# A change to a kernel

A Trainium2 kernel in Tile. Each change is traced through the code before it is run; then its result is given, and at the end why.

## The inputs

From the reference program:

~~~python
D_MODEL = 1024
BATCH = 1
SEQ = 1024
DEPTH = 1
DEC_BATCH = 8
DEC_SEQ = 8
PAST_LEN = 1024
PAGE_SIZE = 128
N_META = 16
ATTN_HEADS = 4
HEAD_DIM = 64
V_DIM = 2 * HEAD_DIM
ATTN_WIDTH = ATTN_HEADS * V_DIM
CONV_WIDTH = D_MODEL - ATTN_WIDTH
QK_COLS = ATTN_HEADS * 2 * HEAD_DIM
IN_COLS = 2 * QK_COLS + ATTN_WIDTH + 3 * CONV_WIDTH
CONV_K = 3
D_FF = 2816
Q_BLOCK = 128
RMS_EPS = 1e-6
SUBLN_EPS = 1e-5
NEG_INF = -1e30
kernel_name = "hymba_diffattn_shortconv_macaron_step"
_drawn_inputs = setup_inputs
def setup_inputs(seed: int = 0) -> dict:
    key = jax.random.key(seed)
    ks = jax.random.split(key, 32)
    n_pages = PAST_LEN // PAGE_SIZE
    n_used = DEC_BATCH * n_pages
    n_pool = n_used + n_used // 4
    f32 = jnp.float32
    def nrm(k, shape, scale):
        return jax.random.normal(k, shape, f32) * scale
    def gain(k):
        return 1.0 + nrm(k, (DEPTH, D_MODEL), 0.05)
    page_table = jax.random.permutation(ks[0], n_pool)[:n_used].reshape(DEC_BATCH, n_pages).astype(jnp.int32)
    return {
        "x_prompt": nrm(ks[1], (BATCH, SEQ, D_MODEL), 1.0),
        "x_sample": nrm(ks[2], (DEC_BATCH, DEC_SEQ, D_MODEL), 1.0),
        "cache_k": nrm(ks[3], (DEPTH, n_pool, PAGE_SIZE, ATTN_HEADS, 2, HEAD_DIM), 1.0),
        "cache_v": nrm(ks[4], (DEPTH, n_pool, PAGE_SIZE, ATTN_HEADS, V_DIM), 1.0),
        "state_conv": nrm(ks[5], (DEPTH, DEC_BATCH, CONV_K - 1, CONV_WIDTH), 1.0),
        "page_table": page_table,
        "meta_tokens": nrm(ks[6], (N_META, D_MODEL), 1.0),
        "ffn1_pre_g": gain(ks[7]),
        "ffn1_w_gate": nrm(ks[8], (DEPTH, D_MODEL, D_FF), D_MODEL ** -0.5),
        "ffn1_w_up": nrm(ks[9], (DEPTH, D_MODEL, D_FF), D_MODEL ** -0.5),
        "ffn1_w_down": nrm(ks[10], (DEPTH, D_FF, D_MODEL), D_FF ** -0.5),
        "ffn1_post_g": gain(ks[11]),
        "mix_pre_g": gain(ks[12]),
        "w_in": nrm(ks[13], (DEPTH, D_MODEL, IN_COLS), D_MODEL ** -0.5),
        "lambda_q1": nrm(ks[14], (DEPTH, HEAD_DIM), 0.1),
        "lambda_k1": nrm(ks[15], (DEPTH, HEAD_DIM), 0.1),
        "lambda_q2": nrm(ks[16], (DEPTH, HEAD_DIM), 0.1),
        "lambda_k2": nrm(ks[17], (DEPTH, HEAD_DIM), 0.1),
        "subln_g": 1.0 + nrm(ks[18], (DEPTH, V_DIM), 0.05),
        "conv_w": nrm(ks[19], (DEPTH, CONV_K, CONV_WIDTH), CONV_K ** -0.5),
        "w_out": nrm(ks[20], (DEPTH, D_MODEL, D_MODEL), D_MODEL ** -0.5),
        "mix_post_g": gain(ks[21]),
        "ffn2_pre_g": gain(ks[22]),
        "ffn2_w_gate": nrm(ks[23], (DEPTH, D_MODEL, D_FF), D_MODEL ** -0.5),
        "ffn2_w_up": nrm(ks[24], (DEPTH, D_MODEL, D_FF), D_MODEL ** -0.5),
        "ffn2_w_down": nrm(ks[25], (DEPTH, D_FF, D_MODEL), D_FF ** -0.5),
        "ffn2_post_g": gain(ks[26]),
    }
def setup_inputs(seed=0):
    import zlib
    import numpy as np
    out = dict(_drawn_inputs(seed))
    spreads = {}
    factors = {'lambda_q1': 8.0, 'subln_g': 2.692, 'ffn2_post_g': 3.556}
    for name, (base, spread) in spreads.items():
        noise = np.random.default_rng([zlib.crc32(name.encode()), seed]).standard_normal(out[name].shape)
        drawn = base * np.exp(spread * noise) if base else spread * noise
        out[name] = __import__('jax').numpy.asarray(drawn.astype(out[name].dtype))
    for name, factor in factors.items():
        out[name] = (out[name] * factor).astype(out[name].dtype)
    return out
~~~

## The kernel

This version passes the check below. Parts that the changes do not touch are left out, as marked.

~~~python
import math
from contextlib import ExitStack, nullcontext
import concourse.bass as bass
import concourse.tile as tile
from concourse import mybir
from concourse._compat import with_exitstack
F32 = mybir.dt.float32
F32R = mybir.dt.float32r
I32 = mybir.dt.int32
AF = mybir.ActivationFunctionType
ALU = mybir.AluOpType
AX = mybir.AxisListType
P = 128
D = 1024
C = D // P
N_META, SEQ = 16, 1024
TP = N_META + SEQ
DB, DT = 8, 8
TS = DB * DT
T = TP + TS
G = 276
HT = 2 * G
# ... lines 23 to 29 stand in the diff
NQ = 512
PAIRS = [(0, 1), (4, 5), (2, 3), (6, 7), (8, 9), (10, 11),
         (16, 20), (17, 21), (12, 13), (18, 22), (19, 23), (14, 15)]
K_ID, K_MASK, K_MNEW, K_E, K_SEL, K_SGN = 0, 128, 640, 960, 1024, 1088
K_W = 1090
@with_exitstack
def hybrid_step(ctx: ExitStack, tc: tile.TileContext, ins, outs, n_pool):
    nc = tc.nc
    pool = lambda name, bufs, space=None: ctx.enter_context(
        tc.tile_pool(name=name, bufs=bufs, **({"space": space} if space else {})))
# ... lines 40 to 42 left out
    dram = pool("dram", 1, bass.MemoryType.DRAM)
    sync, act, dve, gp = nc.sync, nc.scalar, nc.vector, nc.gpsimd
    uid = [0]
    def nm(s):
        uid[0] += 1
        return f"{s}_{uid[0]}"
    f32 = lambda ap: ap.bitcast(F32)
    def enter_psum(**banks):
        entered = []
        for tag, n in banks.items():
            guard = tc.tile_pool(name=f"ps_{tag}", bufs=1, space=bass.MemoryType.PSUM, reuse_waits="tile")
            entered.append((tag, n, guard, guard.__enter__()))
        return [g for _, _, g, _ in entered], {tag: (p, n) for tag, n, _, p in entered}
# ... lines 56 to 58 left out
    FFN_BANKS = {"mm": 6, "st": 2}
    MIX_BANKS = {"qk": 3, "fl": 1, "po": 2, "sa": 2}
    ps_guard, psum = enter_psum(**FFN_BANKS)
    def bank(tag):
        p, n = psum[tag]
        return p.tile([P, 512], F32, tag=tag, name=nm(tag), bufs=n)
    W = mem.tile([P, 7168], F32R, name="W")
    WR = mem.tile([P, 2560], F32, name="WR")
    wset = W.rearrange("p (j h n) -> p j h n", j=7, h=2)
    wraw = WR[:, :2048].rearrange("p (q n) -> p q n", q=4)
    lay = {}
    def enter_layout():
        guard = tc.tile_pool(name="layout", bufs=1, reuse_waits="tile")
        m = guard.__enter__()
        X = [m.tile([P, 15456], F32R, tag=f"X{p}", name=nm("X")) for p in range(2)]
        Y = [m.tile([P, C * HT], F32, tag=f"Y{p}", name=nm("Y")) for p in range(2)]
        lay.update(guard=guard, pool=m, X=X, Y=Y,
                   x14=[x.rearrange("p (j k t) -> p j k t", j=14, k=4) for x in X],
                   xs=[x.rearrange("p (s h t) -> p s h t", s=14, h=2) for x in X],
# ... lines 78 to 87 stand in the diff
    gp.memset(onesD, 1.0 / D)
    misc = const.tile([P, 13], F32, name="misc")
    pt = const.tile([1, DB * NPG], I32, name="pt")
    G_F1PRE, G_F1POST, G_MPRE, G_MPOST, G_F2PRE, G_F2POST = range(6)
    eps_r = const.tile([P, 1], F32, name="eps_r")
    dve.memset(eps_r, RMS_EPS)
# ... lines 94 to 96 left out
    lr = const.tile([P, 2], F32, name="lr")
    sgn = const.tile([P, 1], F32, name="sgn")
    ls = const.tile([P, 2], F32, name="ls")
    def other_constants():
        sync.dma_start(misc, ins["misc"])
        sync.dma_start(pt, ins["page_table"])
# ... lines 103 to 108 stand in the diff
    hid = [[dram.tile([P, HT], F32, name=f"hid{f}_{p}") for p in range(2)] for f in range(NF)]
    q_spill = [dram.tile([P, T], F32, name=f"q_spill{h}") for h in range(H)]
    k_spill = [dram.tile([P, T], F32, name=f"k_spill{h}") for h in range(H)]
    v_spill = dram.tile([H, P, 9, DV], F32, name="v_spill")
    o_spill = [dram.tile([P, T], F32, name=f"o_spill{k}") for k in range(H)]
    c_spill = [dram.tile([P, T], F32, name=f"c_spill{k}") for k in range(4)]
    last_pe, last_dma = [None], [None]
    def dma(dst, src):
        got = sync.dma_start(dst, src)
        last_dma[0] = got.ins
        return got
    def in_turn(f, *args):
        if last_pe[0] is None:
            return f(*args)
        with tc.issue_after(last_pe[0]):
            return f(*args)
    def three(ps, lh, ll, rh, rl, first, last, **kw):
        nc.tensor.matmul(ps, lh, rh, start=first, stop=False, **kw)
        nc.tensor.matmul(ps, lh, rl, start=False, stop=False, **kw)
        last_pe[0] = nc.tensor.matmul(ps, ll, rh, start=False, stop=last, **kw).ins
    def halves(hi, lo, raw, on):
        act.activation(hi, raw, AF.Copy)
        on.tensor_tensor(lo, raw, f32(hi), op=ALU.subtract)
    def temp(tag, n=G, bufs=1):
        return lay["pool"].tile([P, n], F32, tag=tag, name=nm(tag), bufs=bufs)
    def small_tile(tag, shape, bufs=3):
        return small.tile(shape, F32, tag=tag, name=nm(tag), bufs=bufs)
    tables = [None]
    def log_exp():
        if tables[0] == "log_exp":
            return nullcontext()
        tables[0] = "log_exp"
        load = act.preload_act_table_set("natural_log_exp_and_others")
        return tc.issue_after(tc.keep_in_program_order(load).ins)
    def rsqrt(r, ss_ps, q, eps_t, eps):
        with log_exp():
            act.activation(q, ss_ps, AF.Ln, bias=eps_t)
        act.activation(r, q, AF.Exp, scale=-0.5)
        act.activation(q, r, AF.Square, scale=0.5 ** 0.5)
        dve.scalar_tensor_tensor(q, ss_ps, eps, q, op0=ALU.add, op1=ALU.mult)
        dve.scalar_tensor_tensor(r, q, 1.5, r, op0=ALU.subtract, op1=ALU.mult, reverse0=True)
    def mean_r(r, ss):
        for g in range(2):
# ... lines 152 to 205 stand in the diff
        a11, a12, a22, a21 = [wraw[:, q, :] for q in range(4)]
        a3 = WR[:, 2048:2560]
        if n == 0:
            dve.tensor_tensor(a3, a11, a21, op=ALU.add)
        elif n == 1:
            dve.tensor_tensor(a21, a21, a22, op=ALU.add)
        elif n == 2:
            dve.tensor_tensor(a11, a11, a21, op=ALU.add)
        elif n == 5:
            dve.tensor_tensor(a12, a12, a11, op=ALU.add)
        halves(wset[:, n, 0, :], wset[:, n, 1, :], (a11, a21, a11, a12, a3, a12, a22)[n], dve)
    STEPS = [("a", J_P1), ("b", J_Q5), ("a", J_Q6), ("c", J_P2), ("a", J_Q7), ("b", J_P3), ("a", J_Q4)]
    def product(ps, p, j, first):
        x14 = lay["x14"][p]
        for k in range(4):
# ... lines 221 to 231 stand in the diff
            weights_of(src(order[0]))
# ... lines 233 to 241 stand in the diff
                tag, j = STEPS[n]
                first = tag not in banks
                if first:
                    banks[tag] = bank("mm")[:, :G]
                in_turn(product, banks[tag], p, j, first)
                use(n, banks[tag])
            def last(step=step, change=change):
                step(6)
                if change:
                    weights_piece(6)
                    order.pop(0)
                    if order:
                        weights_of(src(order[0]))
            for n in range(6):
                step(n)
                if n == 0 and pending:
# ... lines 258 to 270 stand in the diff
                t = temp(("n1", "n5", "u")[n], bufs=2 if n == 0 else 1)
                act.activation(t, ps, AF.Copy)
                setattr(self, ("n1", "n5", "u")[n], t)
            elif n == 3:
                dve.tensor_tensor(self.n1, ps, self.n1, op=ALU.add)
                self.c11(self.n1)
            elif n == 4:
                dve.scalar_tensor_tensor(self.n5, ps, -1.0, self.n5, op0=ALU.mult, op1=ALU.subtract)
                self.c22(self.n5)
            elif n == 5:
                dve.tensor_tensor(self.u, ps, self.u, op=ALU.add)
                self.c12(self.u)
            else:
                self.c21(ps)
        def c11(self, t):
            pass
        c12 = c22 = c11
    def times_r(t, p, g, on):
        on.tensor_tensor(t, t, lay["R"][p][:, g * G:g * G + G], op=ALU.mult)
# ... lines 290 to 324 stand in the diff
            for i in range(n):
                s = slice(i * 256 + dd * P, i * 256 + dd * P + P)
                t = slice(g * G, g * G + G)
# ... lines 328 to 341 stand in the diff
            todo = [(p, i, f) for p in range(2) for i, f in enumerate(blocks[b + 1])]
            w = wt.pop(n)
            for p in range(2):
                for dd in range(2):
                    for g in range(2):
                        ps = in_turn(sums, p, w, dd, g, b)
                        y = yv[p][:, 2 * q + dd, g * G:g * G + G]
                        if b == 0:
                            act.activation(y, ps, AF.Copy)
                        else:
                            dve.tensor_tensor(y, y, ps, op=ALU.add)
                m = max(2 * q + p - 2, 0), max(2 * q + p - 1, 0)
# ... lines 354 to 459 stand in the diff
            dma(ident, ins["consts"][:, K_ID:K_ID + P])
        v = Y[1][:, 1152 * (h % 2):][:, :1152].rearrange("p (j e) -> p j e", j=9)
        for j0, j1, n in ((0, 4, P), (4, 8, P), (8, 9, 80)):
            ps = bank("st")
            for j in range(j0, j1):
                nc.tensor.transpose(ps[:n, (j - j0) * P:(j - j0 + 1) * P], x[:, j * P:j * P + n], ident)
            act.activation(v[:n, j0:j1, :], ps[:n, :(j1 - j0) * P].rearrange("p (j e) -> p j e", j=j1 - j0), AF.Copy)
        dma(v_spill[h, :, 0:8, :], v[:, 0:8, :])
        dma(v_spill[h, :80, 8, :], v[:80, 8, :])
    cu = Y[0][:, 0:1106]
    cy = [Y[0][:, 1106 + 1104 * n:][:, :1104] for n in range(2)]
    cs = [Y[0][:, 3314 + 80 * n:][:, :80].rearrange("p (b q) -> p b q", b=DB) for n in range(2)]
    rr = [Y[1][:, HT * p:HT * p + HT] for p in range(2)]
    co = [Y[1][:, 2208 + HT * n:][:, :HT] for n in range(4)]
    def conv_ready(j):
        taps = [misc[:, j * 3 + t:j * 3 + t + 1] for t in range(3)]
        y, us = cy[j % 2], cs[j % 2]
        dve.tensor_scalar(y[:, :TP], cu[:, 0:TP], taps[0], None, op0=ALU.mult)
        for t in (1, 2):
            dve.scalar_tensor_tensor(y[:, :TP], cu[:, t:TP + t], taps[t], y[:, :TP], op0=ALU.mult, op1=ALU.add)
        dma(us[:, :, 0:2], ins["state"][j])
        v3 = lambda ap: ap.rearrange("p (b q) -> p b q", b=DB)
        gp.tensor_copy(us[:, :, 2:10], v3(cu[:, 2 + TP:2 + T]))
        yy = v3(y[:, TP:T])
        dve.tensor_scalar(yy, us[:, :, 0:8], taps[0], None, op0=ALU.mult)
        for t in (1, 2):
            dve.scalar_tensor_tensor(yy, us[:, :, t:t + 8], taps[t], yy, op0=ALU.mult, op1=ALU.add)
        for p in range(2):
            gp.tensor_tensor(y[:, p * HT:p * HT + HT], y[:, p * HT:p * HT + HT], lay["R"][p], op=ALU.mult)
        dma(outs["conv_p"][j], cu[:, TP:TP + 2])
        dma(outs["conv_s"][j], us[:, :, 8:10])
    class Product(Parts):
        def __init__(self, j, p):
            self.j, self.p = j, p
        def into(self, g):
            return cu[:, 2 + self.p * HT + g * G:][:, :G]
        def c12(self, t):
            if (self.j, self.p) == (0, 0):
                gp.memset(cu[:, 0:2], 0.0)
                for i in range(2):
                    gp.tensor_tensor(rr[i], lay["R"][i], lay["R"][i], op=ALU.mult)
            dve.tensor_tensor(t, t, self.n5, op=ALU.mult)
            gp.tensor_tensor(self.into(1), t, rr[self.p][:, G:], op=ALU.mult)
        def c21(self, ps):
            dve.scalar_tensor_tensor(self.n1, ps, -1.0, self.n1, op0=ALU.mult, op1=ALU.mult)
            gp.tensor_tensor(self.into(0), self.n1, rr[self.p][:, :G], op=ALU.mult)
            if self.p == 1:
                conv_ready(self.j)
    class Gated(Parts):
        def __init__(self, j, p):
            self.j, self.p = j, p
            self.o = [co[2 * p], co[2 * p + 1]]
        def put(self, n, g, t):
            y = cy[n][:, self.p * HT + g * G:][:, :G]
            gp.tensor_tensor(self.o[n][:, g * G:g * G + G], t, y, op=ALU.mult)
        def c11(self, t):
            self.put(0, 0, t)
        def c22(self, t):
            self.put(1, 1, t)
        def c12(self, t):
            self.put(0, 1, t)
        def c21(self, ps):
            dve.scalar_tensor_tensor(self.o[1][:, :G], ps, -1.0, cy[1][:, self.p * HT:][:, :G], op0=ALU.mult, op1=ALU.mult)
            for n in range(2):
                dma(c_spill[self.j + n][:, self.p * HT:self.p * HT + HT], self.o[n])
    def mixer_unit(u, p):
# ... lines 526 to 532 stand in the diff
    mix_guard = tc.tile_pool(name="mix", bufs=1, reuse_waits="tile")
    mix = mix_guard.__enter__()
    def ring(name, n, w, dt=F32):
        return [mix.tile([P, w], dt, tag=f"{name}{x}", name=nm(name)) for x in range(n)]
    kpages, vpages = ring("kp", 8, 512), ring("vp", 8, 512)
# ... lines 538 to 543 left out
    ks = ring("ks", 1, 320)[0].rearrange("p (h k) -> p h k", h=H)
# ... lines 545 to 554 left out
    gp.memset(onesV, 1.0 / DV)
# ... lines 556 to 560 left out
    dma(cst, ins["consts"])
    def load_qk(h):
        ql, kl, qh, kh = Q[h % 2]
        for lo, hi, src in ((ql, qh, q_spill[h]), (kl, kh, k_spill[h])):
            dma(f32(lo), src[:, :TP])
            halves(hi, lo, f32(lo), dve)
    def load_v(h):
        dma(vbuf[h % 2][:, 0:8, :], v_spill[h, :, 0:8, :])
        dma(vbuf[h % 2][:N_META, 8, :], v_spill[h, :N_META, 8, :])
    load_qk(0)
    load_v(0)
    def mixer_constants():
        lamv, lt = of(tq, "t").rearrange("p (n d) -> p n d", n=4), of(tq, "t")[:, :128].rearrange("p (n d) -> p n d", n=2)
        dma(lamv, ins["lams"].to_broadcast([P, 4, DH]))
        dve.tensor_tensor(lt, lamv[:, 0::2, :], lamv[:, 1::2, :], op=ALU.mult)
        dve.tensor_reduce(ls, lt, op=ALU.add, axis=AX.X)
        act.activation(ls, ls, AF.Exp)
        dve.memset(lr[:, 0:1], 1.0)
        dve.scalar_tensor_tensor(lr[:, 1:2], ls[:, 1:2], -LAMBDA_INIT, ls[:, 0:1], op0=ALU.add, op1=ALU.subtract)
        dve.scalar_tensor_tensor(sgn, cst[:, K_SGN + 1:K_SGN + 2], lr[:, 1:2], cst[:, K_SGN:K_SGN + 1],
                                 op0=ALU.mult, op1=ALU.add)
    mixer_constants()
    def sample_inputs():
        gp.memset(qs_t, 0.0)
        for h in range(H):
            t = of(tq, "t")[:, :TS]
            dma(t, q_spill[h][:, TP:T])
            for m in range(2):
                r = slice(m * DH, (m + 1) * DH)
# ... lines 590 to 594 left out
    def sub_norm(po, ps, n, dst):
        sq, r, q, o = [of(tq, "t")[:, :n] for _ in range(4)]
        act.activation(sq, po, AF.Square)
        nc.tensor.matmul(ps, onesV, sq, start=True, stop=True)
# ... lines 599 to 601 left out
    def prompt_jobs(h):
# ... lines 603 to 605 left out
        def scores(qi):
            rows = N_META if qi == 0 else P
# ... lines 608 to 633 left out
        def weights(got):
            rows, nk, npc, p, mx = got
# ... lines 636 to 647 left out
        def flip(aw, qi):
            rows = N_META if qi == 0 else P
# ... lines 650 to 741 left out
    def sample_gather(pair):
        ps = bank("sa")
        for h in range(H):
            last_pe[0] = nc.tensor.matmul(ps[:, h * 16:h * 16 + 16], s_ob[:, h * DV:(h + 1) * DV],
                                          cst[:, K_SEL + 16 * h:K_SEL + 16 * h + 16], start=True, stop=True).ins
# ... lines 747 to 755 left out
    def stage(kind, *at):
        in_turn({"s": sample_scores, "w": sample_weights, "v": sample_values, "g": sample_gather}[kind], *at)
# ... lines 758 to 762 left out
    for p_ in range(last_pair):
        turns += [("v", p_, 0), ("g", p_ - 1) if p_ else None, ("s", p_ + 1, 0), ("v", p_, 1), None, ("s", p_ + 1, 1),
                  ("w", p_ + 1)]
    turns += [("v", last_pair, 0), ("g", last_pair - 1), ("v", last_pair, 1), ("g", last_pair)]
    turns = [t for t in turns if t]
    jobs = [job for h in range(H) for job in prompt_jobs(h)]
# ... lines 769 to 773 left out
    for step, job in enumerate(jobs):
        if step % 9 == 4 and step // 9 + 1 < H:
            load_qk(step // 9 + 1)
            load_v(step // 9 + 1)
        running = advance(running, [job])
        while turns and (n_turns - len(turns)) * 32 < (step - 1) * n_turns:
            stage(*turns.pop(0))
    while running:
# ... lines 782 to 784 left out
    sps = bank("sa")
    sq, r, q, o = [of(tq, "t")[:, :256] for _ in range(4)]
    act.activation(sq, o_t, AF.Square)
    nc.tensor.matmul(sps[:, :256], onesV, sq, start=True, stop=True)
    rsqrt(r, sps[:, :256], q, eps_s, SUBLN_EPS)
    dve.scalar_tensor_tensor(o, o_t, sub_g, r, op0=ALU.mult, op1=ALU.mult)
    for h in range(H):
        dma(o_spill[h][:, TP:T], o[:, h * TS:h * TS + TS])
    leave(ps_guard)
    mix_guard.__exit__(None, None, None)
    ps_guard, psum = enter_psum(**FFN_BANKS)
# ... lines 796 to 806 stand in the diff
    import concourse.bacc as bacc
    nc = bacc.Bacc("TRN2", target_bir_lowering=False, num_devices=1)
    ins = {k: nc.dram_tensor(f"in_{k}", v.shape, mybir.dt.from_np(v.dtype), kind="ExternalInput").ap()
           for k, v in arrays.items()}
    shapes = {"k_t": (H, P, T), "v_t": (H, P, T), "conv_p": (4, P, 2), "conv_s": (4, P, DB, 2)}
    shapes |= {f"y{i}": (P, C, HT) for i in range(2)}
    outs = {k: nc.dram_tensor(f"out_{k}", s, F32, kind="ExternalOutput").ap() for k, s in shapes.items()}
    with tile.TileContext(nc, schedule_with_timeline_sim=True) as tc:
        hybrid_step(tc, ins, outs, n_pool)
    return nc
def _lay_out(np, i):
    f = np.float32
    g = lambda a: np.ascontiguousarray(a)
    x = np.concatenate([i["meta_tokens"], i["x_prompt"][0], i["x_sample"].reshape(TS, D)], 0)
    xt = x.T.reshape(C, P, T).transpose(1, 0, 2)
    a = {f"x{n}": g(xt[:, :, n * HT:(n + 1) * HT]) for n in range(2)}
    cols = lambda w: w.reshape(C, P, -1, P).transpose(2, 1, 0, 3).reshape(-1, P, 1024)
    quarters = lambda u, v: np.stack([u[..., :NQ], u[..., NQ:], v[..., NQ:], v[..., :NQ]], -2)
    rows = lambda w: g(w.reshape(-1, P, 4, 256).transpose(2, 1, 0, 3).reshape(4, P, -1))
# ... lines 826 to 837 stand in the diff
                                  i["subln_g"][0].reshape(P, 1)], 1))
    a["lams"] = g(np.stack([i[f"lambda_{k}"][0] for k in ("q1", "k1", "q2", "k2")])[None])
    a["page_table"] = g(i["page_table"].reshape(1, DB * NPG))
    n_pool = i["cache_k"].shape[1]
    a["cache_k"] = g(i["cache_k"][0].reshape(n_pool, PAGE, H, P).transpose(0, 3, 2, 1).reshape(n_pool, P, 512))
    a["cache_v"] = g(i["cache_v"][0].reshape(n_pool, PAGE, 512))
    a["state"] = g(i["state_conv"][0].reshape(DB, 2, 4, P).transpose(2, 3, 0, 1))
    c = np.zeros((P, K_W), f)
    r = np.arange(P)
    c[:, K_ID:K_ID + P] = np.eye(P)
    neg = f(-8e30)
    c[:, K_MASK + 384:K_MASK + 512] = np.where(r[None, :] <= r[:, None], 0, neg)
    q = r % 8
    odd = r % 32 // 16
    t = np.arange(80) - 16
    for pair in range(DB // 2):
        ok = (t[None, :] // 8 == (2 * pair + odd)[:, None]) & (t[None, :] >= 0) & (t[None, :] % 8 <= q[:, None])
        c[:, K_MNEW + pair * 80:K_MNEW + pair * 80 + 80] = np.where(ok, 0, neg)
    c[:, K_E:K_E + 64] = (odd * 32 + r // 32 * 8 + q)[:, None] == np.arange(64)[None, :]
    e = np.arange(16)[None, :]
# ... lines 858 to 863 left out
def kernel(**inputs):
    import numpy as np
    from concourse.bass_utils import run_bass_kernel_spmd
    arrays, n_pool = _lay_out(np, {k: np.asarray(v) for k, v in inputs.items()})
    nc = _launch(arrays, n_pool)
    r = run_bass_kernel_spmd(nc, [{f"in_{k}": v for k, v in arrays.items()}], core_ids=[0]).results[0]
    g = lambda k: r[f"out_{k}"]
    y = np.concatenate([g(f"y{n}") for n in range(2)], 2).transpose(2, 1, 0).reshape(T, D)
    kt = g("k_t").transpose(2, 0, 1).reshape(T, H, 2, DH)
    v = g("v_t").transpose(2, 0, 1)
    cp = g("conv_p").transpose(2, 0, 1).reshape(2, 512)
    cs = g("conv_s").transpose(2, 3, 0, 1).reshape(DB, 2, 512)
    c = np.ascontiguousarray
    return (c(y[N_META:TP][None]), c(y[TP:].reshape(DB, DT, D)),
            c(kt[:TP][None, None]), c(v[:TP][None, None]), c(cp[None, None]),
            c(kt[TP:].reshape(1, DB, DT, H, 2, DH)), c(v[TP:].reshape(1, DB, DT, H, DV)), c(cs[None]))
~~~

## The check

Each version is built for the chip and then run in the instruction-level simulator with its race detector on. The run must end, and the outputs must be finite and agree with the reference within bounds. A version can fail by a data race, a semaphore race, a deadlock, NaN or inf, wrong values, a read of memory that it has not written, or a refusal by the build. The simulator fills memory that was never written with NaN and refuses most reads of bytes that still belong to an earlier tile. Tile gives a tile its slot at its first write; tiles of one tag take their slots in the order in which the code first writes them, while other ready work may be reordered; a deadlock over slots is found when the kernel is built.

## Change 1, to the kernel above

~~~diff
--- before.py
+++ after.py
@@ -23,7 +23,7 @@
 H, DH, DV = 4, 64, 128
 FF = 2816
 NF = FF // P
-NBIG, NLAST = 6, 4
+NBIG, NFIRST = 6, 4
 PAGE, NPG = 128, 8
 LAMBDA_INIT = 0.8 - 0.6 * math.exp(-0.0)
 RMS_EPS, SUBLN_EPS = 1e-6, 1e-5
@@ -78,10 +78,13 @@
                    yv=[y.rearrange("p (c t) -> p c t", c=C) for y in Y],
                    R=[m.tile([P, HT], F32, tag=f"R{p}", name=nm("R")) for p in range(2)])
     enter_layout()
-    res_of = lambda p: f32(lay["X"][p][:, 6624:11040]).rearrange("p (a g k t) -> p a k g t", a=2, g=2, k=4)
-    def load_res(p, src):
-        for c in PAIR_K:
-            dma(res_of(p)[:, c // 4, c % 4], src[:, c, :].rearrange("p (g t) -> p g t", g=2))
+    RES = [(6, 8), (12, 6)]
+    def res_of(p, c):
+        s0 = (4 * RES[p][c // 4] + c % 4) * G
+        return f32(lay["X"][p][:, s0:s0 + 5 * G]).rearrange("p (s t) -> p s t", t=G)[:, ::4, :]
+    def load_res(p, src, a):
+        for c in range(4 * a, 4 * a + 4):
+            dma(res_of(p, c), src[:, c, :].rearrange("p (g t) -> p g t", g=2))
     gains = const.tile([P, 6, C], F32, name="gains")
     sync.dma_start(gains, ins["gains"])
     onesD = const.tile([P, P], F32, name="onesD")
@@ -103,6 +106,7 @@
         for g in (G_F1POST, G_F2POST):
             dve.tensor_scalar(gains[:, g, :], gains[:, g, :], 0.5, None, op0=ALU.mult)
         dve.tensor_scalar(sub_g, misc[:, 12:13], 1.0 - LAMBDA_INIT, None, op0=ALU.mult)
+    early = {k: dram.tile([P, 2048], F32, name=f"early_{k}") for k in ("w1", "in", "w2")}
     x_in = [dram.tile([P, C, HT], F32, name=f"x_in{i}") for i in range(2)]
     x_spill = [dram.tile([P, C, HT], F32, name=f"x_spill{i}") for i in range(2)]
     x_mid = [dram.tile([P, C, HT], F32, name=f"x_mid{i}") for i in range(2)]
@@ -152,54 +156,88 @@
             s = slice(g * G, g * G + G)
             ps = bank("st")[:, :G]
             nc.tensor.matmul(ps, onesD, ss[:, s], start=True, stop=True)
-            rsqrt(r[:, s], ps, temp("sq", HT)[:, :G], eps_r, RMS_EPS)
+            rsqrt(r[:, s], ps, temp("sq", bufs=2), eps_r, RMS_EPS)
     def sq_add(ss, src, first):
-        if first:
-            act.activation(ss, src, AF.Square)
-        else:
-            sq = temp("sq", HT)
-            act.activation(sq, src, AF.Square)
-            dve.tensor_tensor(ss, ss, sq, op=ALU.add)
+        for g in range(2):
+            s = slice(g * G, g * G + G)
+            if first:
+                act.activation(ss[:, s], src[:, s], AF.Square)
+            else:
+                sq = temp("sq", bufs=2)
+                act.activation(sq, src[:, s], AF.Square)
+                dve.tensor_tensor(ss[:, s], ss[:, s], sq, op=ALU.add)
     J_P1, J_Q5, J_Q6, J_P2, J_Q7, J_P3, J_Q4 = range(7)
     PAIR_K = [0, 4, 1, 5, 2, 6, 3, 7]
-    def quarters_of(p, k, w):
+    def quarters(p):
         x14, yv = lay["x14"][p], lay["yv"][p]
-        ks = slice(k, k + w)
-        quarter = lambda c, g: yv[:, c:c + w, g * G:g * G + G]
-        b11, b12, b21, b22 = quarter(k, 0), quarter(k, 1), quarter(4 + k, 0), quarter(4 + k, 1)
-        if p == 0:
-            t = [temp("n1", bufs=2), temp("n1", bufs=2), temp("n5")]
-            t = [x[:, None, :] for x in t] if w == 1 else t
-        else:
-            t = [lay["Y"][0][:, w * G * i:w * G * i + w * G].rearrange("p (k t) -> p k t", k=w) for i in range(3)]
-        def split(j, raw):
-            halves(x14[:, 7 + j, ks, :], x14[:, j, ks, :], raw, dve)
-        dve.tensor_tensor(t[0], b11, b12, op=ALU.subtract)
-        dve.scalar_tensor_tensor(t[1], t[0], -1.0, b22, op0=ALU.mult, op1=ALU.subtract)
-        split(0, b11)
-        split(1, t[0])
-        yield
-        dve.tensor_tensor(b12, b22, b12, op=ALU.subtract)
-        dve.scalar_tensor_tensor(t[2], t[1], -1.0, b21, op0=ALU.mult, op1=ALU.subtract)
-        split(2, t[1])
-        split(3, b21)
-        yield
-        split(4, b12)
-        split(5, b22)
-        split(6, t[2])
-        yield
-    def prepare(p, ready, g):
+        for k in range(4):
+            b11, b12, b21, b22 = [yv[:, c, g * G:g * G + G] for c in (k, k + 4) for g in range(2)]
+            def split(j, raw):
+                halves(x14[:, 7 + j, k, :], x14[:, j, k, :], raw, dve)
+            t1, t6 = temp("n1", bufs=2), temp("n1", bufs=2)
+            dve.tensor_tensor(t1, b11, b12, op=ALU.subtract)
+            dve.scalar_tensor_tensor(t6, t1, -1.0, b22, op0=ALU.mult, op1=ALU.subtract)
+            split(0, b11)
+            split(1, t1)
+            yield
+            t7, t4 = temp("n5"), temp("n1", bufs=2)
+            dve.tensor_tensor(t7, b22, b12, op=ALU.subtract)
+            dve.scalar_tensor_tensor(t4, t6, -1.0, b21, op0=ALU.mult, op1=ALU.subtract)
+            split(2, t6)
+            split(3, b21)
+            yield
+            split(4, t7)
+            split(5, b22)
+            split(6, t4)
+            yield
+    def heads(p, ready, g):
         ss2 = temp("ss2", HT)
         for n, (c, x) in enumerate(ready):
             sq_add(ss2, x, n == 0)
             act.activation(x, x, AF.Copy, scale=gains[:, g, c:c + 1])
             yield
-            if p == 0 and n % 2:
-                yield from quarters_of(p, n // 2, 1)
-            elif n % 4 == 3:
-                yield from quarters_of(p, n // 4 * 2, 2)
         mean_r(lay["R"][p], ss2)
         yield
+    class Background:
+        def __init__(self, *named):
+            self.named = list(named)
+        def step(self):
+            while self.named:
+                if next(self.named[0][1], self) is not self:
+                    return
+                self.named.pop(0)
+        def need(self, name):
+            while any(n == name for n, _ in self.named):
+                self.step()
+    def in_step(*gens):
+        gens = list(gens)
+        while gens:
+            gens = [g for g in gens if next(g, gens) is not gens]
+            yield
+    def plain(u, p, raw, use, outer, step):
+        def part(cs, gs):
+            for c in cs:
+                for g in gs:
+                    for n in range(2):
+                        q = (0, 3)[n] if c < 4 else (1, 2)[n]
+                        w = raw[:, q * NQ + c % 4 * P:][:, :P]
+                        last_pe[0] = nc.tensor.matmul(banks[n, g], w, lay["yv"][p][:, c, g * G:g * G + G],
+                                                      start=c == PAIR_K[0], stop=c == PAIR_K[-1]).ins
+        banks = {}
+        if outer:
+            banks.update({(n, g): bank("mm")[:, :G] for g in range(2) for n in range(2)})
+            for c in PAIR_K:
+                in_turn(part, [c], range(2))
+                step()
+            for g in range(2):
+                use.plain(g, banks[0, g], banks[1, g])
+        else:
+            for g in range(2):
+                banks.update({(n, g): bank("mm")[:, :G] for n in range(2)})
+                for i in range(0, 8, 2):
+                    in_turn(part, PAIR_K[i:i + 2], [g])
+                    step()
+                use.plain(g, banks[0, g], banks[1, g])
     def weights_of(src):
         dma(wraw, src)
     def weights_piece(n):
@@ -221,11 +259,20 @@
             s = slice(k * P, (k + 1) * P)
             three(ps, wset[:, j, 0, s], wset[:, j, 1, s], x14[:, 7 + j, k, :], x14[:, j, k, :],
                   first and k == 0, k == 3, skip_group_check=True)
-    def seven(jobs, src, uses, background=iter(()), loaded=False):
+    late_raw = f32(W[:, 5120:7168])
+    def phase(n, src, early, late, uses, background, loaded=False):
+        raws = {late: late_raw, 1 - late: WR[:, :2048]}
         if not loaded:
-            weights_of(src(jobs[0][0]))
-            for n in range(7):
-                weights_piece(n)
+            weights_of(src(1 - late))
+        dma(late_raw, early)
+        for u, p in [(0, 0), (1, 0), (0, 1)] if late == 0 else [(0, 0), (0, 1), (1, 0)]:
+            background.need(("h", p))
+            plain(u, p, raws[u], uses(u, p), u == 0, background.step)
+        seven([(2, 0), (2, 1), (1, 1)] + [(u, p) for u in range(3, n) for p in range(2)], src, uses, background)
+    def seven(jobs, src, uses, background):
+        weights_of(src(jobs[0][0]))
+        for n in range(7):
+            weights_piece(n)
         order = [u for i, (u, _) in enumerate(jobs) if i == 0 or jobs[i - 1][0] != u]
         order.pop(0)
         if order:
@@ -233,9 +280,7 @@
         pending = None
         for i, (u, p) in enumerate(jobs):
             change = i + 1 < len(jobs) and jobs[i + 1][0] != u
-            if p:
-                for _ in background:
-                    pass
+            background.need(("x", p))
             use = uses(u, p)
             banks = {}
             def step(n, p=p, use=use, banks=banks):
@@ -258,13 +303,9 @@
                     pending()
                 if change:
                     weights_piece(n)
-                for _ in range(BG):
-                    next(background, None)
+                background.step()
             pending = last
         pending()
-        for _ in background:
-            pass
-    BG = 1
     class Parts:
         def __call__(self, n, ps):
             if n in (0, 1, 2):
@@ -290,35 +331,39 @@
     class Hidden(Parts):
         def __init__(self, f, p):
             self.f, self.p = f, p
-            n = 4 + (2 * f + p) % 4
-            self.h = lay["yv"][0][:, n, :]
         def gated(self, t, g):
             times_r(t, self.p, g, dve)
             act.activation(t, t, AF.Silu)
             tables[0] = "silu"
             times_r(t, self.p, g, gp)
+        def put(self, t, g):
+            dma(hid[self.f][self.p][:, g * G:g * G + G], t)
         def c11(self, t):
             self.gated(t, 0)
         def c12(self, t):
             self.gated(t, 1)
-            dve.tensor_tensor(self.h[:, G:], t, self.n5, op=ALU.mult)
+            dve.tensor_tensor(t, t, self.n5, op=ALU.mult)
+            self.put(t, 1)
         def c21(self, ps):
-            dve.scalar_tensor_tensor(self.h[:, :G], ps, -1.0, self.n1, op0=ALU.mult, op1=ALU.mult)
-            dma(hid[self.f][self.p], self.h)
+            dve.scalar_tensor_tensor(self.n1, ps, -1.0, self.n1, op0=ALU.mult, op1=ALU.mult)
+            self.put(self.n1, 0)
+        def plain(self, g, gate, up):
+            t = temp("u")
+            dve.tensor_tensor(t, gate, lay["R"][self.p][:, g * G:g * G + G], op=ALU.mult)
+            act.activation(t, t, AF.Silu)
+            tables[0] = "silu"
+            times_r(t, self.p, g, gp)
+            dve.tensor_tensor(t, t, up, op=ALU.mult)
+            self.put(t, g)
     def load_inputs(slot, src, on):
         dma(f32(slot[:, 0, :]), src)
         halves(slot[:, 1, :], slot[:, 0, :], f32(slot[:, 0, :]), on)
-    def down(src, where, blocks, w_main, w_last, places_main, g_post, g_pre, res, dst):
-        main, last_fs = blocks[:-1], blocks[-1]
+    def down(src, where, blocks, w_src, place, g_post, g_pre, res, dst):
         X, xs, yv, R = lay["X"], lay["xs"], lay["yv"], lay["R"]
+        nb = len(blocks) - 1
         def slot(b, p, i):
             t, s0 = where(b, p)
             return xs[t][:, s0 + i]
-        def unit(view, raw, wsrc, n):
-            lo, hi, raw = view[:, :n], view[:, n:2 * n], raw[:, :n]
-            dma(raw, wsrc)
-            halves(hi, lo, raw, dve)
-            return lo, hi
         def sums(p, w, dd, g, b):
             ps = bank("mm")[:, :G]
             n = len(blocks[b])
@@ -328,14 +373,22 @@
                 x = slot(b, p, i)
                 three(ps, w[1][:, s], w[0][:, s], x[:, 1, t], x[:, 0, t], i == 0, i == n - 1)
             return ps
-        items = [(b, q) for b in range(len(main)) for q in range(4)]
+        items = [(b, q) for b in range(nb) for q in range(4)]
         wt = {}
         def load_item(n):
-            if n < len(items):
-                b, q = items[n]
-                wt[n] = unit(places_main(n), WR[:, :1536], w_main(b, q), 256 * len(main[b]))
+            b, q = items[n] if n < len(items) else (nb, n - len(items))
+            w = 256 * len(blocks[b])
+            raw = WR[:, n % 2 * 1024:][:, :w] if w <= 1024 else WR[:, :w]
+            if b == nb and q >= 2:
+                view = X[1][:, 6624 + 3072 * (q - 2):]
+            else:
+                view = place(n)
+            lo, hi = view[:, :w], view[:, w:2 * w]
+            dma(raw, w_src(b, q))
+            halves(hi, lo, raw, dve)
+            wt[n] = lo, hi
         for p in range(2):
-            for i, f in enumerate(main[0]):
+            for i, f in enumerate(blocks[0]):
                 load_inputs(slot(0, p, i), src(f, p), gp if i % 3 == 2 else dve)
             load_item(p)
         for n, (b, q) in enumerate(items):
@@ -354,106 +407,110 @@
                 for p_, i, f in todo[m[0] * len(todo) // 6:m[1] * len(todo) // 6]:
                     load_inputs(slot(b + 1, p_, i), src(f, p_), gp if i % 2 else dve)
             load_item(n + 2)
-            if b == len(main) - 1 and q < 2:
-                wt[f"l{q}"] = unit(X[1][:, (4416, 13248)[q]:][:, :2048], WR[:, 1536:], w_last(q), 1024)
-        for q in (2, 3):
-            wt[f"l{q}"] = unit(X[1][:, 6624 + 2048 * (q - 2):][:, :2048], WR[:, 1536:], w_last(q), 1024)
+        ni = len(items)
+        load_item(ni + 2)
+        load_item(ni + 3)
+        def ready(p):
+            mean_r(R[p], R[p])
+            for c in PAIR_K:
+                x = yv[p][:, c, :]
+                x3 = x.rearrange("p (g t) -> p g t", g=2)
+                dve.scalar_tensor_tensor(x, x, gains[:, g_post, c:c + 1], R[p], op0=ALU.mult, op1=ALU.mult)
+                dve.tensor_tensor(x3, x3, res_of(p, c), op=ALU.add)
+                dma(dst[p][:, c, :], x)
+                yield c, x
         def junction(p):
-            xr, r = res_of(p), R[p]
-            mean_r(r, r)
-            yield
-            def ready():
-                for c in PAIR_K:
-                    x = yv[p][:, c, :]
-                    dve.scalar_tensor_tensor(x, x, gains[:, g_post, c:c + 1], r, op0=ALU.mult, op1=ALU.mult)
-                    x3 = x.rearrange("p (g t) -> p g t", g=2)
-                    dve.tensor_tensor(x3, x3, xr[:, c // 4, c % 4], op=ALU.add)
-                    dma(dst[p][:, c, :], x)
-                    yield c, x
             if g_pre is None:
-                yield from (None for _ in ready())
-            else:
-                yield from prepare(p, ready(), g_pre)
-        load_res(0, res[0])
-        first = None
-        nb = len(blocks) - 1
+                return [(("h", p), (None for _ in ready(p)))]
+            return [(("h", p), heads(p, ready(p), g_pre)), (("x", p), quarters(p))]
+        load_res(0, res[0], 0)
+        load_res(0, res[0], 1)
+        load_res(1, res[1], 0)
+        first = Background()
         for p in range(2):
-            for q in range(4):
+            for q in (0, 1, 2, 3) if p == 0 else (0, 2, 1, 3):
                 for dd in range(2):
                     d = 2 * q + dd
                     for g in range(2):
-                        ps = in_turn(sums, p, wt[f"l{q}"], dd, g, nb)
+                        ps = in_turn(sums, p, wt[ni + q], dd, g, nb)
                         y = yv[p][:, d, g * G:g * G + G]
                         dve.tensor_tensor(y, y, ps, op=ALU.add)
-                        if first:
-                            for _ in range(2):
-                                next(first, None)
+                        for _ in range(2):
+                            first.step()
                     sq_add(R[p], yv[p][:, d, :], d == 0)
+                if p and q == 2:
+                    load_res(1, res[1], 1)
             if p == 0:
-                first = junction(0)
-            else:
-                load_res(1, res[1])
-        for _ in first:
-            pass
-        return junction(1)
+                first = Background(*junction(0))
+        while first.named:
+            first.step()
+        return Background(*junction(1))
     def ffn_down(w, res, dst, g_post, g_pre):
-        blocks = [range(0, 6), range(6, 12), range(12, 18), range(18, 22)]
-        places = lambda n: lay["X"][0][:, 3072 * n:3072 * n + 3072] if n < 2 else W[:, n % 2 * 3072:][:, :3072]
-        return down(lambda f, p: hid[f][p], lambda b, p: (p, (6, 0, 6, 0)[b]), blocks, lambda b, q: ins[f"{w}_dnm"][b, q],
-                    lambda q: ins[f"{w}_dnl"][q], places, g_post, g_pre, res, dst)
-    def first_jobs(n):
-        return [(0, 0), (1, 0), (1, 1), (0, 1)] + [(u, p) for u in range(2, n) for p in range(2)]
+        blocks = [range(0, 4), range(4, 10), range(10, 16), range(16, 22)]
+        place = lambda n: lay["X"][0][:, 2048 * n:] if n < 2 else W[:, n % 2 * 3072:]
+        return down(lambda f, p: hid[f][p], lambda b, p: (p, (6, 0, 6, 0)[b]), blocks,
+                    lambda b, q: ins[f"{w}_dnm"][b - 1, q] if b else ins[f"{w}_dnf"][q], place, g_post, g_pre, res, dst)
     def entering(p):
         for c in PAIR_K:
             yield c, lay["yv"][p][:, c, :]
-    for c in PAIR_K:
+    dma(lay["yv"][0][:, 0, :], ins["x0"][:, 0, :])
+    weights_of(ins["w1_gu"][0])
+    for c in PAIR_K[1:]:
         dma(lay["yv"][0][:, c, :], ins["x0"][:, c, :])
-    weights_of(ins["w1_gu"][0])
-    for n in range(7):
-        weights_piece(n)
+    dma(early["w1"], ins["w1_gu"][1])
     for c in PAIR_K:
         dma(lay["yv"][1][:, c, :], ins["x1"][:, c, :])
-    for _ in prepare(0, entering(0), G_F1PRE):
-        pass
+    background = Background((("h", 0), heads(0, entering(0), G_F1PRE)),
+                            (("h", 1), in_step(heads(1, entering(1), G_F1PRE), quarters(0))),
+                            (("x", 0), iter(())), (("x", 1), quarters(1)))
+    background.need(("h", 0))
     other_constants()
-    for p_ in range(2):
-        dma(x_in[p_], ins[f"x{p_}"])
-    seven(first_jobs(NF), lambda f: ins["w1_gu"][f], Hidden, prepare(1, entering(1), G_F1PRE), loaded=True)
+    phase(NF, lambda f: ins["w1_gu"][f], early["w1"], 1, Hidden, background, loaded=True)
+    dma(early["in"], ins["w_in"][0])
+    dma(early["w2"], ins["w2_gu"][0])
     background = ffn_down("w1", x_in, x_spill, G_F1POST, G_MPRE)
     Y = lay["Y"]
     ov = [Y[0][:, 1104 * n:1104 * n + 1104] for n in range(4)]
     class Unit2(Parts):
         def __init__(self, u, p):
             self.units, self.p = PAIRS[u], p
+            if u >= 4:
+                self.rows = [ov[2 * (u % 2) + n] for n in range(2)]
+        def put(self, n, g, src, on, scale=None):
+            u, s = self.units[n], slice(g * G, g * G + G)
+            t = slice(self.p * HT + g * G, self.p * HT + g * G + G)
+            r = lay["R"][self.p][:, s]
+            if u >= 8:
+                to = self.rows[n][:, t]
+            elif scale or on is None:
+                to = temp("n1", bufs=2) if scale else temp("u")
+            else:
+                to = src
+            if scale:
+                dve.scalar_tensor_tensor(to, src, scale, r, op0=ALU.mult, op1=ALU.mult)
+            else:
+                (on or dve).tensor_tensor(to, src, r, op=ALU.mult)
             if u < 4:
-                self.o = [Y[0][:, HT * (4 - 4 * p + 2 * (u % 2) + n):][:, :HT] for n in range(2)]
-            else:
-                self.o = [ov[2 * (u % 2) + n][:, p * HT:p * HT + HT] for n in range(2)]
-                self.rows = [ov[2 * (u % 2) + n] for n in range(2)]
-        def put(self, n, g, t):
-            s = slice(g * G, g * G + G)
-            gp.tensor_tensor(self.o[n][:, s], t, lay["R"][self.p][:, s], op=ALU.mult)
+                dma(q_spill[u][:, t], to)
+            elif u < 8:
+                dma(outs["k_t"][u - 4][:, t], to)
+                dma(k_spill[u - 4][:, t], to)
         def c11(self, t):
-            self.put(0, 0, t)
+            self.put(0, 0, t, gp)
         def c22(self, t):
-            self.put(1, 1, t)
+            self.put(1, 1, t, gp)
         def c12(self, t):
-            self.put(0, 1, t)
+            self.put(0, 1, t, gp)
         def c21(self, ps):
-            dve.scalar_tensor_tensor(self.o[1][:, :G], ps, -1.0, lay["R"][self.p][:, :G], op0=ALU.mult, op1=ALU.mult)
-            for n, u in enumerate(self.units):
-                store(u, self.p, self.o[n])
-                if u >= 8 and self.p:
-                    store_values(u - 8, self.rows[n])
-    def store(u, p, x):
-        h, s = u % 4, slice(p * HT, p * HT + HT)
-        if u < 4:
-            dma(q_spill[h][:, s], x)
-        elif u < 8:
-            dma(outs["k_t"][h][:, s], x)
-            dma(k_spill[h][:, s], x)
-        else:
-            dma(outs["v_t"][h][:, s], x)
+            self.put(1, 0, ps, dve, -1.0)
+            if self.units[0] >= 8:
+                for n, u in enumerate(self.units):
+                    dma(outs["v_t"][u - 8][:, self.p * HT:self.p * HT + HT], self.rows[n][:, self.p * HT:self.p * HT + HT])
+                    if self.p:
+                        store_values(u - 8, self.rows[n])
+        def plain(self, g, *both):
+            for n, ps in enumerate(both):
+                self.put(n, g, ps, None)
     def store_values(h, x):
         ident = Y[1][:, 2304:2304 + P]
         if h == 0:
@@ -526,7 +583,7 @@
         if u < 6:
             return Unit2(u, p)
         return Gated(2 * (u // 9), p) if u in (8, 11) else Product({6: 0, 7: 1, 9: 2, 10: 3}[u], p)
-    seven(first_jobs(12), lambda u: ins["w_in"][u], mixer_unit, background)
+    phase(12, lambda u: ins["w_in"][u], early["in"], 0, mixer_unit, background)
     leave(ps_guard)
     lay["guard"].__exit__(None, None, None)
     ps_guard, psum = enter_psum(**MIX_BANKS)
@@ -796,11 +853,11 @@
     enter_layout()
     last_pe[0] = None
     both = lambda k, p: (o_spill[k] if k < 4 else c_spill[k - 4])[:, p * HT:p * HT + HT]
-    background = down(both, lambda b, p: (p, 0) if b else (0, 6 + 4 * p), [range(4, 8), range(0, 4)], lambda b, q: ins["w_out"][1, q],
-                      lambda q: ins["w_out"][0, q], lambda n: W[:, n % 3 * 2048:][:, :2048], G_MPOST, G_F2PRE, x_spill, x_mid)
-    seven(first_jobs(NF), lambda f: ins["w2_gu"][f], Hidden, background)
-    for _ in ffn_down("w2", x_mid, [outs["y0"], outs["y1"]], G_F2POST, None):
-        pass
+    background = down(both, lambda b, p: (p, 0) if b else (0, 6 + 2 * p), [range(4, 6), [6, 7, 0, 1, 2, 3]],
+                      lambda b, q: ins["w_out_l"][q] if b else ins["w_out_f"][q], lambda n: W[:, n % 2 * 3072:],
+                      G_MPOST, G_F2PRE, x_spill, x_mid)
+    phase(NF, lambda f: ins["w2_gu"][f], early["w2"], 0, Hidden, background)
+    ffn_down("w2", x_mid, [outs["y0"], outs["y1"]], G_F2POST, None).need(("h", 1))
     lay["guard"].__exit__(None, None, None)
     leave(ps_guard)
 def _launch(arrays, n_pool):
@@ -826,12 +883,13 @@
     for n, s in (("w1", "ffn1"), ("w2", "ffn2")):
         a[f"{n}_gu"] = g(quarters(cols(i[f"{s}_w_gate"][0]), cols(i[f"{s}_w_up"][0])))
         w = i[f"{s}_w_down"][0]
-        a[f"{n}_dnm"] = g(np.stack([rows(w[b * NBIG * P:(b + 1) * NBIG * P]) for b in range(3)]))
-        a[f"{n}_dnl"] = rows(w[3 * NBIG * P:])
+        a[f"{n}_dnf"] = rows(w[:NFIRST * P])
+        a[f"{n}_dnm"] = g(np.stack([rows(w[(NFIRST + b * NBIG) * P:][:NBIG * P]) for b in range(3)]))
     w = cols(i["w_in"][0])
     a["w_in"] = g(quarters(w[[u for u, _ in PAIRS]], w[[v for _, v in PAIRS]]))
     w = i["w_out"][0]
-    a["w_out"] = g(np.stack([rows(w[:512]), rows(w[512:])]))
+    a["w_out_f"] = rows(w[512:768])
+    a["w_out_l"] = rows(np.concatenate([w[768:], w[:512]], 0))
     a["gains"] = g(np.stack([i[k][0].reshape(C, P).T for k in
                              ("ffn1_pre_g", "ffn1_post_g", "mix_pre_g", "mix_post_g", "ffn2_pre_g", "ffn2_post_g")], 1))
     a["misc"] = g(np.concatenate([i["conv_w"][0].reshape(3, 4, P).transpose(2, 1, 0).reshape(P, 12),
~~~

### Trace

1. The hunks in order.
   - NFIRST replaces NLAST.
   - `res_of`/`load_res` take residual slots inside X per half.
   - `early` adds DRAM copies of three weight units.
   - `sq_add`/`mean_r` work in halves with tag "sq".
   - `quarters`, `heads`, `Background` and `plain` replace the generator; quarters now uses tags "n1" and "n5" for both halves.
   - `phase` puts raw weights in `late_raw`, W columns 5120..7167.
   - `Hidden` writes hid from temps.
   - `down` uses a 4,6,6,6 split, with weight views from `place` in X[0] or W.
   - `Unit2` writes through temps.
   - The tail uses `w_out_f`/`w_out_l`; `_lay_out` packs dnf, dnm and w_out to match.

2. Residual slots. G=276, so one j-plane of X is 1104 columns. `RES = [(6, 8), (12, 6)]`.
   - For p=0, j is 6,7 and 8,9, columns 6624..11039. For p=1, a=0 takes j 12,13.
   - With c%4=3, s0 = 51·276 and the end is 56·276 = 15456, exactly the width of X.
   - The last down block uses slots 0..5, columns 0..6623. Views for q=2,3 lie at X[1] 6624..12767, below 13248.
   - For p=1, a=1 (6624..8831) overlaps the q=2 view, but is loaded under `if p and q == 2`, after the last read of that view. The residuals are clean.

3. Plain products. `raws = {late: late_raw, 1 - late: WR[:, :2048]}`.
   - For w1, late=1: WR holds unit 0 and early["w1"] holds unit 1. For the others, late=0 and early holds unit 0. They agree.
   - `q = (0, 3)[n] if c < 4 else (1, 2)[n]` matches the quarter order u-low, u-high, v-high, v-low.
   - `outer` takes four mm banks of six. `start` falls on c=0 and `stop` on c=7, each group in its own bank.
   - `weights_piece` overwrites W only after these matmuls in program order.

4. Can "n1" deadlock? Its bufs are 2. A Hidden job keeps n1 until `c21`, and that step's product is queued behind the next job's step 0 by `in_turn`. If quarters(1) were still unfinished then, `t1` and `t6` would need the slot.
   - In w1, `need(("h", 1))` already yields once into quarters(1), and jobs (0,1) and (1,0) add 16 steps against 12 yields.
   - With late=0 there are 8+8+8 = 24 steps against 9 from heads plus 12.
   - Quarters(1) is traced before `seven` begins, and Hidden.plain uses only "u". No cycle arises here.

5. The early copies. `dma(early["w1"], ins["w1_gu"][1])` has destination [P, 2048] and source [P, 4, 512], since `quarters` in `_lay_out` stacks on axis -2. Both hold 2048 contiguous elements per row. Whether the builder takes unequal shapes with equal counts is not shown, and the Trainium skill does not say. This stays an open risk, not a finding.

6. Weight views in `ffn_down`. `place = lambda n: lay["X"][0][:, 2048 * n:] if n < 2 else W[...]`. For blocks[0] = 0..3, w = 1024.
   - Item 0: lo X[0] 0..1023, hi 1024..2047.
   - Item 1: lo 2048..3071, hi 3072..4095.
   - Block 0 inputs sit in slots 6..9 of each X, 6624..11039, so they do not touch these views.
   - Block 1 inputs go to `(6, 0, 6, 0)[b]` = slots 0..5, columns 0..6623 of X[p]. The question is whether slots 0..3 of X[0] are refilled before items 0 and 1 are finished.

7. The prefetch, inside `for p in range(2)`, follows that half's matmuls: `m = max(2 * q + p - 2, 0), max(2 * q + p - 1, 0)`. todo has 12 entries.
   - q=0, p=0 gives (0,0); q=0, p=1 gives (0,0). Nothing is loaded, and item 0 is finished.
   - q=1, p=0 gives (0,1): todo[0:2], so p_=0, f=4 to slot 0 (0..1103) and f=5 to slot 1 (1104..2207).
   - q=1, p=1 gives (1,2): slots 2,3, after that half's matmuls.
   - q=3, p=1 gives (5,6), the final pair.

   Slot 1 overlaps item 1's lo at 2048..2207, and item 1 still has its p=1 matmuls to come. With the former 3072-column spacing item 1 started at 3072, above 2207; the new spacing loses that gap.

8. Does something close it? `w = wt.pop(n)` is taken once before the p loop, with no copy. For p=1, `three(ps, w[1][:, s], w[0][:, s], ...)` reads w[0] at `s = slice(i * 256 + dd * P, ...)`.
   - At i=0, dd=0 it reads X[0] 2048..2175, wholly inside the overwritten range. At i=0, dd=1 it reads 2176..2303, of which 2176..2207 are overwritten.
   - Slot 1 spans lo 1104..1655 and hi 1656..2207, so the overwritten bytes hold the high part of hidden block 5.
   - Tile orders the accesses: the write waits for the p=0 reads, and the p=1 reads follow the write. This is no race and no stale tile, since X[0] is one long-lived tile, and the values are finite.

9. Size of the error. The lo weights are a rounding residue far below 2816**-0.5 ≈ 0.019. In their place stand hidden activations, multiplied by x[:, 1] of f=0, the hidden high part, over 128 contraction rows. For q=1, output columns 256..383 and 32 more are off by an amount comparable with or above the true sum, for every p=1 token. Half 1 includes the late prompt tokens and all sample tokens. The RMS statistic is also disturbed. The same occurs in the second ffn_down, feeding y1 directly.

10. The remaining place, the out projection. Its `place` is W at n%2·3072; w is 512 and then 1536. Block 0 inputs occupy slots 6..9 of X[0], and block 1 takes slots 0..5. Each W half is rewritten only after its item's two halves. Nothing overlaps.

11. Weighing. The overlap in steps 7 and 8 follows from program order on every schedule and corrupts both down projections with finite values. The shape question in step 5 could stop the build earlier, but nothing printed shows a refusal. The forecast is finite outputs that miss the reference.

Verdict before the run: it gives wrong values (chance of passing: 4 in 100).

### Result

The version produced NaN or inf.

~~~text
NonfiniteError: x_in1_101 has 70656 nan elements, 100%
~~~

## Trying a fix

The message reports all 70656 elements of a read from `x_in1` as NaN. That is 128 × 552, one `src[:, c, :]` slice of a [P, C, HT] tile. `ffn_down("w1", x_in, ...)` hands `x_in` to `load_res`, but change 1 deleted `dma(x_in[p_], ins[f"x{p_}"])`, the writer of both copies. `x_in` is still allocated and read, so DRAM that was never written reaches `res_of`. A repair can fill both tiles before that down projection. Restoring the two copies at their old place does this and leaves the new residual slots and the DRAM source alone. The overlap of steps 7 and 8 is separate and also real: item 1 at columns 2048..4095 meets slot 1, which ends at 2207. The former 3072 spacing is restored for it.

~~~diff
--- before.py
+++ after.py
@@ -448,5 +448,5 @@
     def ffn_down(w, res, dst, g_post, g_pre):
         blocks = [range(0, 4), range(4, 10), range(10, 16), range(16, 22)]
-        place = lambda n: lay["X"][0][:, 2048 * n:] if n < 2 else W[:, n % 2 * 3072:]
+        place = lambda n: lay["X"][0][:, 3072 * n:] if n < 2 else W[:, n % 2 * 3072:]
         return down(lambda f, p: hid[f][p], lambda b, p: (p, (6, 0, 6, 0)[b]), blocks,
                     lambda b, q: ins[f"{w}_dnm"][b - 1, q] if b else ins[f"{w}_dnf"][q], place, g_post, g_pre, res, dst)
@@ -466,4 +466,6 @@
     background.need(("h", 0))
     other_constants()
+    for p_ in range(2):
+        dma(x_in[p_], ins[f"x{p_}"])
     phase(NF, lambda f: ins["w1_gu"][f], early["w1"], 1, Hidden, background, loaded=True)
     dma(early["in"], ins["w_in"][0])
~~~

Both `x_in` tiles are whole before `load_res` reads them. Item 1 now spans 3072..5119, above slots 0 and 1 and below the inputs at 6624. Slots 2 and 3, columns 2208..4415, are filled only after its p=1 matmuls. Neither edit adds on-chip space. The remaining risk is a later fault that the early NaN hid, in the mixer or the second feed-forward, but the layouts and orders read there agree. Chance of passing: 85 in 100.

The patched version passed the check.

The run confirms that the patched version builds and passes; it was not run on a chip. The restored copies cure the reported fault and give up the change's removal of that loop. The 3072 spacing removes the overlap that steps 7 and 8 derive, in both calls of `ffn_down`, at the price of the closer packing. No run tried either hunk alone, so the need for the second is shown by the arithmetic only.

## Why change 1 failed

The deciding rule, that the simulator fills memory that was never written with NaN, belongs to the check; the missing write is in the code. A chip would be harmed too: it would add whatever HBM held there to the residual stream. In the earlier passing kernel the loop that change 1 deleted supplied these bytes.

The trace in hindsight. Step 1 never listed the deleted `x_in` loop, and step 2 then ended "The residuals are clean" after checking only where and when `load_res` writes. It assumed that the source still held the input. Searching the new text for `x_in` shows one allocation, one use as `res`, and no `dma` into it; step 11 therefore ranked the wrong fault first and forecast finite outputs, which the run refutes.

The arithmetic of steps 6 to 8 holds on recount, and it describes a real wrong-values fault, but no run shows it. In the patched version slots 2 to 4 still share columns with item 1, yet slots 2 and 3 are loaded after its p=1 matmuls, and slot 4 later still.

Step 5's open shape question did not stop the build, since the run reached the simulator.

To carry over. When a change deletes a copy into a DRAM tile, search for every remaining read of that tile, arguments such as `res` included, and name who now writes it. Checking the destination of a moved load says nothing about its source.
